# A change to a kernel

A Trainium2 kernel in Tile. Each change is traced through the code before it is run; then its result is given, and at the end why.

## The inputs

From the reference program:

~~~python
D_MODEL = 1024
BATCH = 1
SEQ = 256
DEPTH = 2
GRID_W = 64
CTX_LEN = 256
EPS = 1e-6
CHUNK = 64
F32 = jnp.float32
NA_HEAD_DIM = 64
NA_WIDTH = D_MODEL // 2
NA_HEADS = NA_WIDTH // NA_HEAD_DIM
WIN_ROWS = 8
WIN_COLS = 16
COL_BLOCK = 16
HG_WIDTH = D_MODEL // 2
HG_HEAD_DIM = 128
HG_HEADS = HG_WIDTH // HG_HEAD_DIM
EVEN_IN = 3 * NA_WIDTH + 5 * HG_WIDTH
EVEN_MIX = NA_WIDTH + HG_WIDTH
SSD_INNER = 2 * D_MODEL
SSD_HEAD_DIM = 64
SSD_HEADS = SSD_INNER // SSD_HEAD_DIM
SSD_GROUPS = 4
SSD_STATE = 128
SSD_CONV = 3
SSD_XBC = SSD_INNER + 2 * SSD_GROUPS * SSD_STATE
SSD_IN = SSD_INNER + SSD_XBC + 2 * SSD_HEADS
D_FF = ((8 * D_MODEL // 3 + 127) // 128) * 128
FFN_CONV = 3
N_EVEN = (DEPTH + 1) // 2
N_ODD = DEPTH // 2
kernel_name = 'hybrid_natten_hgrn2_ssd_prefix_dit'
~~~

The reference program's inputs, by name, type and shape:

~~~text
x: float32 [1, 256, 1024]
c: float32 [1, 1024]
ctx: float32 [1, 256, 1024]
c_ctx: float32 [1024]
w_mod: float32 [2, 1024, 6144]
b_mod: float32 [2, 6144]
norm_mix: float32 [2, 1024]
norm_ffn: float32 [2, 1024]
ffn_w_up: float32 [2, 1024, 5632]
ffn_conv_w: float32 [2, 3, 2816]
ffn_conv_b: float32 [2, 2816]
ffn_w_down: float32 [2, 2816, 1024]
hy_w_in: float32 [1, 1024, 4096]
hy_w_out: float32 [1, 1024, 1024]
na_q_gain: float32 [1, 64]
na_k_gain: float32 [1, 64]
na_rpb: float32 [1, 8, 15, 31]
hg_out_gain: float32 [1, 128]
hg_lb_fwd: float32 [3, 512]
hg_lb_bwd: float32 [3, 512]
ssd_w_in: float32 [1, 1024, 5184]
ssd_conv_w: float32 [1, 3, 3072]
ssd_conv_b: float32 [1, 3072]
ssd_dt_bias_fwd: float32 [1, 32]
ssd_dt_bias_bwd: float32 [1, 32]
ssd_a_log_fwd: float32 [1, 32]
ssd_a_log_bwd: float32 [1, 32]
ssd_d: float32 [1, 32]
ssd_norm_gain: float32 [1, 2048]
ssd_w_out: float32 [1, 2048, 1024]
~~~

## The kernel

This version passes the check below. Parts that the changes do not touch are left out, as marked.

~~~python
from contextlib import ExitStack
import numpy as np
import concourse.bass as bass
import concourse.tile as tile
from concourse import mybir
F32 = mybir.dt.float32
F32R = mybir.dt.float32r
I32 = mybir.dt.int32
U8 = mybir.dt.uint8
AF = mybir.ActivationFunctionType
ALU = mybir.AluOpType
AX = mybir.AxisListType
P = 128
T = 512
S = 256
NK = 8
D_FF = 2816
NFF = D_FF // P
FF_CHUNKS = ((0, 8), (8, 7), (15, 7))
EPS = 1e-6
NEG = -1e30
STREAMS = (0, 1)
def cust(ap, off, dims):
    return bass.AP(tensor=ap.tensor, offset=ap.offset + off,
                   ap=[list(ap.ap[0])] + [list(d) for d in dims])
def mod_cols(g, kt):
    if g == 0:
        return kt, 8 + kt
    if g == 2:
        return 24 + kt, 32 + kt
    i = (16 if kt < 4 else 40) + 2 * (kt % 4)
    return i, i + 1
class Net:
    def __init__(self, tc, ctx, ins, out):
        self.tc, self.nc, self.ctx, self.i, self.out = tc, tc.nc, ctx, ins, out
        nc = self.nc
        pool = lambda name, bufs, **kw: ctx.enter_context(tc.tile_pool(name=name, bufs=bufs, **kw))
        self.const = pool("const", 1)
        self.main = pool("main", 1)
        self.w = pool("w", 1)
        self.psA = pool("psA", 3, space=bass.MemoryType.PSUM)
        self.psS = pool("psS", 2, space=bass.MemoryType.PSUM)
        self.psB = pool("psB", 3, space=bass.MemoryType.PSUM)
        self.n = 0
        c = self.const
        def load(name, shape, dt=F32, eng=None):
            t = c.tile(shape, dt, name=f"c_{name}")
            (eng or nc.scalar).dma_start(t, ins[name])
            return t
        self.cc = load("cc", [P, NK, 2], eng=nc.sync)
        self.ident = load("ident", [P, P])
        self.gains = load("gains", [P, 4, NK])
        self.bmod = load("bmod", [P, 2, 48])
        self.h = self.main.tile([P, NK, T], F32, name="h")
        self.ones = c.tile([P, P], F32, name="ones")
        nc.vector.memset(self.ones, 1.0)
        self.eps = c.tile([P, 1], F32, name="eps")
        nc.vector.memset(self.eps, EPS)
        self.modT = c.tile([P, 2, 48, 2], F32, name="modT")
        self.A = c.tile([P, 2, 2, NK, 2], F32, name="A")
        self.pending = []
        s = c.tile([P, NK, 32], F32, name="silu_c")
        nc.vector.memset(s, 0.0)
        nc.scalar.activation(s[:, :, 0:2], self.cc, AF.Silu)
        self.silu_c = s
        self.load = load
    def load_params(self):
        self.small = self.load("small", [P, 32])
        self.fconv = self.load("fconv", [P, 2, NFF, 4])
        self.sconv = self.load("sconv", [P, 24, 4])
    def act_set(self, n, after):
        with self.tc.issue_after(after.ins):
            self.nc.scalar.add_instruction(mybir.InstLoadActFuncSet(
                name=self.nc.get_next_instruction_name(), act_func_set_id=n, engine=mybir.EngineType.Activation,
                ins=[], outs=[]))
    def nm(self, s):
        self.n += 1
        return f"{s}_{self.n}"
    def ps_a(self):
        return self.psA.tile([P, T], F32, tag="a", name=self.nm("a"))
    def ps_s(self):
        return self.psS.tile([P, T], F32, tag="s", name=self.nm("s"))
    def ps_b(self):
        return self.psB.tile([P, T], F32, tag="b", name=self.nm("b"))
    def wsplit(self, src, shape):
        nc = self.nc
        n = shape[1] * shape[2]
        raw = self.w.tile([P, 1024], F32, tag="raw", bufs=5, name=self.nm("raw"))[:, :n]
        nc.sync.dma_start(raw.rearrange("p (a b) -> p a b", a=shape[1]), src)
        hi = self.w.tile([P, 1024], F32R, tag="whi", bufs=4, name=self.nm("whi"))[:, :n]
        lo = self.w.tile([P, 1024], F32R, tag="wlo", bufs=4, name=self.nm("wlo"))[:, :n]
        nc.scalar.copy(hi, raw)
        nc.vector.tensor_tensor(out=lo, in0=raw, in1=hi.bitcast(F32), op=ALU.subtract)
        v = lambda t: t.rearrange("p (a b) -> p a b", a=shape[1])
        return v(hi), v(lo)
    def mm3(self, ps, whi, wlo, xhi, xlo, first, last):
        mm = self.nc.tensor.matmul
        mm(ps, whi, xlo, start=first, stop=False)
        mm(ps, whi, xhi, start=False, stop=False)
        mm(ps, wlo, xhi, start=False, stop=last)
    def proj(self, ps, src, xhi, xlo, k0=0, nk=NK, first=True, last=True, toks=slice(0, T)):
        whi, wlo = self.wsplit(src, [P, nk, P])
        for k in range(nk):
            self.mm3(ps, whi[:, k, :], wlo[:, k, :], xhi[:, k0 + k, toks], xlo[:, k0 + k, toks],
                     first and k == 0, last and k == nk - 1)
    def proj_tm(self, pss, srcs, xhi, xlo, tiles, width):
        kb = 1024 // width
        for b, src in enumerate(srcs):
            whi, wlo = self.wsplit(src, [P, kb, width])
            for kk in range(kb):
                k = b * kb + kk
                for ps, tt in zip(pss, tiles):
                    tok = slice(tt * P, (tt + 1) * P)
                    mm = self.nc.tensor.matmul
                    mm(ps, xhi[:, k, tok], wlo[:, kk, :], start=(k == 0), stop=False)
                    mm(ps, xhi[:, k, tok], whi[:, kk, :], start=False, stop=False)
                    mm(ps, xlo[:, k, tok], whi[:, kk, :], start=False, stop=(k == NK - 1))
    def mod_block(self, l, g, kt, pool=None, bufs=2):
        nc = self.nc
        ps = self.ps_b()
        w = (pool or self.w).tile([P, NK, 2 * P], F32, tag="wm", bufs=bufs, name=self.nm("wm"))
        nc.sync.dma_start(w, self.i["wmod"][l, g, kt])
        for k in range(NK):
            j = k % 4
            nc.tensor.matmul(ps[32 * j:32 * j + 32, :2 * P], self.silu_c[:, k, :], w[:, k, :], start=(k < 4), stop=(k >= 4))
        rows = self.w.tile([P, 2 * P], F32, tag="mrow", bufs=1, name=self.nm("mrow"))
        nc.vector.tensor_copy(rows, ps[:, :2 * P])
        for c in range(2):
            nc.tensor.transpose(ps[:, (2 + c) * P:(3 + c) * P], rows[:, c * P:(c + 1) * P], self.ident)
        i0, i1 = mod_cols(g, kt)
        res = self.w.tile([P, 2, 2], F32, tag="mres", bufs=2, name=self.nm("mres"))
        nc.vector.tensor_reduce(out=res, in_=cust(ps, 2 * P, [[P, 2], [1, 2], [32, 4]]), axis=AX.X, op=ALU.add)
        dst = cust(self.modT[:, l, i0, :], 0, [[(i1 - i0) * 2, 2], [1, 2]])
        bias = cust(self.bmod[:, l, i0:i0 + 1], 0, [[i1 - i0, 2], [0, 2]])
        nc.vector.tensor_tensor(out=dst, in0=res, in1=bias, op=ALU.add)
        if g != 1:
            which = 0 if g == 0 else 1
            nc.vector.tensor_scalar(out=self.A[:, l, which, kt, :], in0=self.modT[:, l, i1, :], scalar1=1.0,
                                    scalar2=self.gains[:, 2 * which + l, kt:kt + 1], op0=ALU.add, op1=ALU.mult)
    def bg(self, n=1):
        for _ in range(n):
            if self.pending:
                self.mod_block(*self.pending.pop(0))
    def mod(self, l, chunk, k, s):
        return self.modT[:, l, chunk * 8 + k, s:s + 1]
    def rsqrt(self, out, ps, n):
        self.nc.scalar.activation(out, ps, AF.Ln, bias=self.eps, scale=1.0 / n)
        self.nc.scalar.activation(out, out, AF.Exp, scale=-0.5)
    def rsqrt_few(self, y, x, n, pool):
        nc = self.nc
        c = y.shape[-1]
        v, t = (pool.tile([P, 4], F32, tag=g, bufs=1, name=self.nm(g))[:, :c] for g in ("rsv", "rst"))
        nc.vector.tensor_scalar(out=v, in0=x, scalar1=1.0 / n, scalar2=EPS, op0=ALU.mult, op1=ALU.add)
        yi = y.bitcast(I32)
        nc.vector.tensor_scalar(out=yi, in0=v.bitcast(I32), scalar1=1, scalar2=None, op0=ALU.logical_shift_right)
        nc.vector.tensor_scalar(out=yi, in0=yi, scalar1=-1.0, scalar2=float(0x5F3759DF), op0=ALU.mult, op1=ALU.add)
        for _ in range(3):
            nc.vector.tensor_tensor(out=t, in0=y, in1=y, op=ALU.mult)
            nc.vector.scalar_tensor_tensor(out=t, in0=t, scalar=-0.5, in1=v, op0=ALU.mult, op1=ALU.mult)
            nc.vector.scalar_tensor_tensor(out=y, in0=t, scalar=1.5, in1=y, op0=ALU.add, op1=ALU.mult)
    def sumsq(self, k, tok):
        nc = self.nc
        n = tok.stop - tok.start
        if k == 0:
            self.acc = self.w.tile([P, T], F32, tag="nacc", bufs=1, name=self.nm("nacc"))[:, :n]
            nc.scalar.activation(self.acc, self.h[:, k, tok], AF.Square)
        else:
            sq = self.w.tile([P, T], F32, tag="nsq", bufs=1, name=self.nm("nsq"))[:, :n]
            nc.scalar.activation(sq, self.h[:, k, tok], AF.Square)
            nc.vector.tensor_tensor(out=self.acc, in0=self.acc, in1=sq, op=ALU.add)
    def norm_r(self, n):
        nc = self.nc
        nt = n // P
        ps = self.ps_b()
        for b in range(nt):
            nc.tensor.matmul(ps[:, b:b + 1], self.acc[:, b * P:(b + 1) * P], self.ones[:, 0:1], start=True, stop=True)
        r = self.w.tile([P, 4], F32, tag="nr", bufs=1, name=self.nm("nr"))[:, :nt]
        self.rsqrt_few(r, ps[:, :nt], 1024, self.w)
        pr = self.ps_b()[:, :n]
        for b in range(nt):
            nc.tensor.matmul(pr[:, b * P:(b + 1) * P], r[:, b:b + 1].to_broadcast([P, P]), self.ident, start=True, stop=True)
        return pr
    def norm_u(self, l, which, k, r, xhi, xlo, streams, pool):
        nc = self.nc
        lo_t = streams[0] * S
        ch_sh = (0, 3)[which]
        t = pool.tile([P, T], F32, tag="nt", bufs=2, name=self.nm("nt"))
        for s in streams:
            tok, rel = slice(s * S, (s + 1) * S), slice(s * S - lo_t, s * S - lo_t + S)
            a, sh = self.A[:, l, which, k, s:s + 1], self.mod(l, ch_sh, k, s)
            nc.vector.scalar_tensor_tensor(out=t[:, rel], in0=self.h[:, k, tok], scalar=a, in1=r[:, rel],
                                           op0=ALU.mult, op1=ALU.mult)
            nc.scalar.activation(xhi[:, k, tok], t[:, rel], AF.Identity, bias=sh)
            nc.vector.scalar_tensor_tensor(out=xlo[:, k, tok], in0=t[:, rel], scalar=sh, in1=xhi[:, k, tok].bitcast(F32),
                                           op0=ALU.add, op1=ALU.subtract)
    def norm_mod(self, l, which, xhi, xlo, streams, pool):
        r = self.norm_r(S * len(streams))
        for k in range(NK):
            self.norm_u(l, which, k, r, xhi, xlo, streams, pool)
    def residual(self, l, chunk, n, ps, streams, final=False):
        for s in streams:
            off = s * S if len(streams) == 2 else 0
            self.nc.vector.scalar_tensor_tensor(
                out=self.h[:, n, s * S:(s + 1) * S], in0=ps[:, off:off + S], scalar=self.mod(l, chunk, n, s),
                in1=self.h[:, n, s * S:(s + 1) * S], op0=ALU.mult, op1=ALU.add)
        if final:
            self.sumsq(n, slice(streams[0] * S, (streams[-1] + 1) * S))
    def split_to(self, hi, lo, src):
        self.nc.scalar.copy(hi, src)
        self.nc.vector.tensor_tensor(out=lo, in0=src, in1=hi.bitcast(F32), op=ALU.subtract)
    def conv3(self, out, ps, cw, nseq):
        nc = self.nc
        nc.scalar.activation(out, ps, AF.Identity, bias=cw[:, 3:4], scale=cw[:, 1:2])
        o = out.rearrange("p (s t) -> p s t", s=nseq)
        a = ps.rearrange("p (s t) -> p s t", s=nseq)
        nc.vector.scalar_tensor_tensor(out=o[:, :, 1:], in0=a[:, :, :S - 1], scalar=cw[:, 0:1], in1=o[:, :, 1:],
                                       op0=ALU.mult, op1=ALU.add)
        nc.vector.scalar_tensor_tensor(out=o[:, :, :S - 1], in0=a[:, :, 1:], scalar=cw[:, 2:3],
                                       in1=o[:, :, :S - 1], op0=ALU.mult, op1=ALU.add)
    def ffn(self, l, streams, xhi, xlo, last):
        nc, tc = self.nc, self.tc
        n = S * len(streams)
        toks = slice(streams[0] * S, (streams[-1] + 1) * S)
        with tc.tile_pool(name=f"ffn{l}", bufs=1) as p:
            self.norm_mod(l, 1, xhi, xlo, streams, p)
            self.bg(4)
            for c, (f0, nf) in enumerate(FF_CHUNKS):
                hh = p.tile([P, NK, n], F32R, tag="hh", name=self.nm("hh"))
                hl = p.tile([P, NK, n], F32R, tag="hl", name=self.nm("hl"))
                for j in range(nf):
# ... lines 231 to 233 left out
                    self.proj(pv, self.i["wup"][l, NFF + f], xhi, xlo, toks=toks)
                    if not last and f % 2 == 1 and f < 8:
                        self.bg()
                    t = p.tile([P, n], F32, tag="t", bufs=2, name=self.nm("t"))
# ... lines 238 to 241 left out
                for m in range(NK):
                    ps = self.ps_a()[:, :n]
                    self.proj(ps, self.i["wdn"][l, m, :, f0:f0 + nf], hh, hl, nk=nf, toks=slice(0, n))
                    self.residual(l, 5, m, ps, streams, not last and c == len(FF_CHUNKS) - 1)
                    if last and c == len(FF_CHUNKS) - 1:
                        nc.scalar.dma_start(self.out[:, m, :], self.h[:, m, S:T])
    def hgrn_consts(self, p):
        nc = self.nc
        x = p.tile([P, 2, 3, 4], F32, name="lbx")
        nc.scalar.dma_start(x, self.i["hg_lb"])
        m = p.tile([P, 2, 4], F32, name="lbm")
        nc.vector.tensor_tensor(out=m, in0=x[:, :, 0], in1=x[:, :, 1], op=ALU.max)
        nc.vector.tensor_tensor(out=m, in0=m, in1=x[:, :, 2], op=ALU.max)
        nc.vector.tensor_tensor(out=x, in0=x, in1=m.unsqueeze(2).to_broadcast([P, 2, 3, 4]), op=ALU.subtract)
        nc.scalar.activation(x, x, AF.Exp)
        o = p.tile([P, 2, 4], F32, name="lbo")
        lb = p.tile([P, 2, 4], F32, name="lb")
        nc.vector.tensor_tensor(out=o, in0=x[:, :, 1], in1=x[:, :, 2], op=ALU.add)
        nc.vector.tensor_tensor(out=m, in0=o, in1=x[:, :, 0], op=ALU.add)
        nc.vector.reciprocal(m, m)
        nc.vector.tensor_tensor(out=lb, in0=x[:, :, 0], in1=m, op=ALU.mult)
        nc.vector.tensor_tensor(out=o, in0=o, in1=m, op=ALU.mult)
        return lb, o
    def hgrn_pair(self, pr, xhi, xlo, p, lb, om, first=None):
        nc = self.nc
# ... lines 267 to 269 left out
        Q = p.tile([P, 2, 2, T], F32, tag="Q", bufs=2, name=self.nm("Q"))
        K = p.tile([P, 2, 2, T], F32, tag="K", bufs=2, name=self.nm("K"))
        f = p.tile([P, 2, 2, T], F32, tag="f", bufs=1, name=self.nm("f"))
        v = p.tile([P, 4, 2, P], F32, tag="v", bufs=2, name=self.nm("v"))
        for kind in range(4):
            for hh in range(2):
                hd = 2 * pr + hh
                if first and 2 * kind + hh < len(first):
                    ps = first[2 * kind + hh]
                else:
                    ps = self.ps_a()
                    self.proj(ps, win[(12, 28, 16, 20)[kind] + hd], xhi, xlo)
                    self.bg()
                if kind == 0:
                    nc.scalar.activation(q[:, hh], ps, AF.Silu)
                elif kind == 1:
                    nc.scalar.activation(gate[:, hh], ps, AF.Silu)
                else:
                    d = kind - 2
                    ff, kk = f[:, 1 - d, hh], K[:, d, hh]
                    nc.scalar.activation(ff, ps, AF.Sigmoid)
                    nc.scalar.activation(kk, ps, AF.Sigmoid, scale=-1.0)
                    nc.vector.tensor_scalar(out=ff, in0=ff, scalar1=om[:, d, hd:hd + 1], scalar2=lb[:, d, hd:hd + 1],
                                            op0=ALU.mult, op1=ALU.add)
                    nc.vector.tensor_scalar(out=kk, in0=kk, scalar1=om[:, d, hd:hd + 1], scalar2=None, op0=ALU.mult)
        pv = [(self.ps_a() if b < 3 else self.ps_s())[:, 0:256] for b in range(4)]
        self.proj_tm(pv, [self.i["wi0"][pr, b] for b in range(2)], xhi, xlo, range(4), 256)
        self.bg(2)
        for tt in range(4):
            nc.scalar.copy(v[:, tt].rearrange("p a b -> p (a b)"), pv[tt])
        att = p.tile([P, 2, 2, 2, S], F32, tag="att", bufs=1, name=self.nm("att"))
        attc = p.tile([P, 8, 32], F32, tag="attc", bufs=1, name=self.nm("attc"))
        blocks = lambda j, nj, t0, nt: cust(att[j:j + nj], t0, [[2 * S, 4], [S + P, 2], [1, nt]])
        flat = lambda t, a: t[:, a].rearrange("p h t -> p (h t)")
        mm = nc.tensor.matmul
        units = [(hh, b) for hh in range(2) for b in range(4)]
        half = lambda t, a, m, h: cust(t[:, a], h * m, [[2 * m, W2 // (2 * m)], [1, m]])
        tot = lambda a, m, h: cust(f[:, a], h * m, [[2 * m, W2 // (2 * m)], [0, m]])
        one = lambda a, m, h: cust(f[:, a], h * m, [[2 * m, W2 // (2 * m)]])
# ... lines 309 to 311 left out
        for m in (0, 1, 2, 4, 8, 16, 32, 64):
            lev = m.bit_length()
            if m < 32:
                kc = p.tile([P, 2, T], F32, tag="kc", bufs=2, name=self.nm("kc"))
# ... lines 316 to 337 left out
            elif m == 32:
# ... lines 339 to 346 left out
                for j in range(4):
                    nc.scalar.copy(blocks(32 * j, 32, 32 * (j ^ 1), 32),
                                   ps[32 * j:32 * j + 32, :256].rearrange("p (a b t) -> p a b t", a=4, b=2))
            else:
                ps = self.ps_b()
                for u, (hh, b) in enumerate(units):
                    for d in (0, 1):
# ... lines 354 to 365 left out
        for hh in range(2):
            ps = self.ps_b()
            for st in STREAMS:
                b0, b1 = slice(st * S, st * S + P), slice(st * S + P, st * S + S)
                o = st * S
                nc.tensor.matmul(ps[:, o:o + P], K[:, 0, hh, b0], Q[:, 1, hh, b1], start=True, stop=True)
                nc.tensor.matmul(ps[:, o + P:o + S], K[:, 1, hh, b1], Q[:, 0, hh, b0], start=True, stop=True)
            nc.scalar.copy(cust(att[:, hh], P, [[2 * S, 2], [1, S]]), ps.rearrange("p (a t) -> p a t", a=2))
        for hh in range(2):
            tf = lambda a, b: f[:, a, hh, b * P:b * P + 1]
            scl = lambda t, s: nc.vector.tensor_scalar(out=t, in0=t, scalar1=s, scalar2=None, op0=ALU.mult)
            scl(Q[:, 1, hh, 3 * P:4 * P], tf(1, 2))
            scl(Q[:, 0, hh, 2 * P:3 * P], tf(0, 3))
            scl(K[:, 0, hh, 0:P], tf(1, 1))
            scl(K[:, 1, hh, P:2 * P], tf(0, 0))
        kT = p.tile([P, 2, 2, 2, P], F32, tag="kT", bufs=1, name=self.nm("kT"))
        Sx = p.tile([P, 2, 2, P], F32, tag="Sx", bufs=1, name=self.nm("Sx"))
        psS = self.ps_b()
        for d in (0, 1):
            ps = self.ps_b()
            for hh in range(2):
                for b in range(2):
                    nc.tensor.transpose(ps[:, (2 * hh + b) * P:(2 * hh + b + 1) * P], K[:, d, hh, b * P:(b + 1) * P],
                                        self.ident)
            nc.scalar.copy(kT[:, d].rearrange("p a b c -> p (a b c)"), ps)
            for hh in range(2):
                for b in range(2):
                    o = (2 * d + hh) * P
                    nc.tensor.matmul(psS[:, o:o + P], kT[:, d, hh, b], v[:, b, hh], start=(b == 0), stop=(b == 1))
        nc.scalar.copy(Sx.rearrange("p a b c -> p (a b c)"), psS)
        for hh in range(2):
            ps = self.ps_b()
            for st in STREAMS:
                o = ps[:, st * S:(st + 1) * S]
                for b in range(2):
                    nc.tensor.matmul(o, v[:, 2 * st + b, hh], att[:, hh, st, b], start=(b == 0),
                                     stop=(b == 1 and st == 0))
                if st == 1:
                    for d in (0, 1):
                        nc.tensor.matmul(o, Sx[:, d, hh], Q[:, 1 - d, hh, S:T], start=False, stop=(d == 1))
            y = self.h[:, 4 + 2 * pr + hh]
            sq = p.tile([P, T], F32, tag="sq", bufs=2, name=self.nm("sq"))
            last = nc.scalar.activation(sq, ps, AF.Square)
            if hh == 0:
                self.act_set(6, last)
            nc.vector.scalar_tensor_tensor(out=y, in0=ps, scalar=self.small[:, 2:3], in1=gate[:, hh],
                                           op0=ALU.mult, op1=ALU.mult)
            pn = self.ps_b()
            nc.tensor.matmul(pn, self.ones, sq, start=True, stop=True)
            self.rsqrt(sq, pn, P)
            nc.vector.tensor_tensor(out=y, in0=y, in1=sq, op=ALU.mult)
    def attention(self, xhi, xlo, mhi, mlo, p):
        nc = self.nc
        win = self.i["win0"]
        qn = p.tile([P, 4, T], F32, name="qn")
        kn = p.tile([P, 4, T], F32, name="kn")
        va = p.tile([P, 4, T], F32, name="va")
        pv = [self.ps_a() if b < 3 else self.ps_s() for b in range(4)]
        self.proj_tm(pv, [self.i["wv0"][b] for b in range(4)], xhi, xlo, range(4), 512)
        self.bg(3)
        for tt in range(4):
            last = nc.scalar.copy(va[:, tt], pv[tt])
        self.act_set(6, last)
        for i in range(4):
            for dst, base, col in ((qn, 0, 0), (kn, 4, 1)):
# ... lines 431 to 433 left out
                sq = p.tile([P, T], F32, tag="sq", bufs=2, name=self.nm("sq"))
                nc.scalar.activation(sq, ps, AF.Square)
                pn = self.ps_b()
                nc.tensor.matmul(pn, self.blk2, sq, start=True, stop=True)
                self.rsqrt(sq, pn, 64)
                nc.vector.scalar_tensor_tensor(out=dst[:, i], in0=ps, scalar=self.qkg[:, col:col + 1], in1=sq,
                                               op0=ALU.mult, op1=ALU.mult)
            for st in (0, 1):
                nkey = 2 if st == 0 else 4
                w = nkey * P
                pTs = []
                for e in range(2):
                    hd, rows = 2 * i + e, slice(64 * e, 64 * e + 64)
                    pT = p.tile([P, 4, S], F32, tag="pT", bufs=3, name=self.nm("pT"))
                    pTs.append(pT)
                    for qt in range(2):
                        ps = self.ps_s()[:, :w]
                        nc.tensor.matmul(ps, qn[rows, i, st * S + qt * P:st * S + (qt + 1) * P], kn[rows, i, :w],
                                         start=True, stop=True)
                        if st == 1:
                            bias = p.tile([P, S], F32, tag="bias", bufs=3, name=self.nm("bias"))
                            nc.sync.dma_start(bias, self.i["bias"][hd, qt])
                            nc.vector.tensor_tensor(out=ps[:, S:], in0=ps[:, S:], in1=bias, op=ALU.add)
                        sm = p.tile([P, 4], F32, tag="sm", bufs=4, name=self.nm("sm"))
                        nc.vector.tensor_reduce(out=sm[:, 0:1], in_=ps, axis=AX.X, op=ALU.max, negate=True)
                        pr = p.tile([P, T], F32, tag="pr", bufs=3, name=self.nm("pr"))[:, :w]
                        nc.scalar.activation(pr, ps, AF.Exp, bias=sm[:, 0:1], accum_out=sm[:, 1:2])
                        nc.vector.reciprocal(sm[:, 2:3], sm[:, 1:2])
                        nc.vector.tensor_scalar(out=pr, in0=pr, scalar1=sm[:, 2:3], scalar2=None, op0=ALU.mult)
                        pt = self.ps_b()[:, :w]
                        for b in range(nkey):
                            nc.tensor.transpose(pt[:, b * P:(b + 1) * P], pr[:, b * P:(b + 1) * P], self.ident)
                        nc.scalar.copy(pT[:, :nkey, qt * P:(qt + 1) * P], pt.rearrange("p (b t) -> p b t", b=nkey))
                po = self.ps_b()
                for b in range(nkey):
                    for e in range(2):
                        hd = 2 * i + e
                        nc.tensor.matmul(po[64 * e:64 * e + 64, :S], va[:, b, hd * 64:(hd + 1) * 64], pTs[e][:, b, :],
                                         start=(b == 0), stop=(b == nkey - 1))
                self.split_to(mhi[:, i, st * S:(st + 1) * S], mlo[:, i, st * S:(st + 1) * S], po[:, :S])
    def hybrid(self, xhi, xlo):
        nc, tc = self.nc, self.tc
        with ExitStack() as es:
            p0 = es.enter_context(tc.tile_pool(name="hy0", bufs=1))
            first = [self.ps_a() if n < 3 else self.ps_s() for n in range(5)]
            with tc.tile_pool(name="nm0", bufs=1) as p:
                for k in range(NK):
                    nc.sync.dma_start(self.h[:, k], self.i["xT"][:, k])
                    self.sumsq(k, slice(0, T))
                r = self.norm_r(T)
                self.mod_block(0, 0, 0, p, 3)
                for k in range(NK):
                    whi, wlo = self.wsplit(self.i["win5"][k], [P, 5, P])
                    if k + 1 < NK:
                        self.mod_block(0, 0, k + 1, p, 3)
                    self.norm_u(0, 0, k, r, xhi, xlo, STREAMS, p)
                    for n in range(5):
                        self.mm3(first[n], whi[:, n], wlo[:, n], xhi[:, k], xlo[:, k], k == 0, k == NK - 1)
            self.load_params()
            self.pending = [(0, 1, k) for k in range(NK)] + [(0, 2, k) for k in range(NK)]
            self.masks = p0.tile([P, 5, 32], U8, name="masks")
            self.id32 = p0.tile([P, 32], F32, name="id32")
            nc.scalar.dma_start(self.id32, self.i["id32"])
            self.blk2 = p0.tile([P, P], F32, name="blk2")
            nc.scalar.dma_start(self.blk2, self.i["blk2"])
            with tc.tile_pool(name="mkw", bufs=1) as p:
                mf = p.tile([P, 5, 32], F32, name="mf")
                nc.scalar.dma_start(mf, self.i["masks"])
                nc.vector.tensor_copy(self.masks, mf)
            lb, om = self.hgrn_consts(p0)
            self.qkg = p0.tile([P, 2], F32, name="qkg")
            nc.vector.tensor_scalar(out=self.qkg[:, 0:1], in0=self.small[:, 0:1], scalar1=0.125, scalar2=None,
                                    op0=ALU.mult)
            nc.vector.tensor_copy(self.qkg[:, 1:2], self.small[:, 1:2])
            with tc.tile_pool(name="hg", bufs=1) as p:
                for pr in range(2):
                    self.hgrn_pair(pr, xhi, xlo, p, lb, om, first if pr == 0 else None)
            p = es.enter_context(tc.tile_pool(name="na", bufs=1))
            mhi = p.tile([P, 4, T], F32R, name="mhi")
            mlo = p.tile([P, 4, T], F32R, name="mlo")
            self.attention(xhi, xlo, mhi, mlo, p)
            for i in range(4, NK):
                self.split_to(xhi[:, i], xlo[:, i], self.h[:, i])
            nc.sync.dma_start(self.h, self.i["xT"])
            self.bg(16)
            self.pending = [(1, g, k) for g in (0, 2, 1) for k in range(NK)]
            for n in range(NK):
                ps = self.ps_a()
                whi, wlo = self.wsplit(self.i["wo0"][n], [P, NK, P])
                for c, k in enumerate((4, 5, 6, 7, 0, 1, 2, 3)):
                    hi, lo = (xhi, xlo) if k >= 4 else (mhi, mlo)
                    self.mm3(ps, whi[:, k], wlo[:, k], hi[:, k], lo[:, k], c == 0, c == 7)
                self.residual(0, 2, n, ps, STREAMS, True)
    def ssd(self, xhi, xlo):
        nc, tc = self.nc, self.tc
        with ExitStack() as es:
            with tc.tile_pool(name="nm1", bufs=1) as pn:
                self.norm_mod(1, 0, xhi, xlo, STREAMS, pn)
            self.bg(4)
            p = es.enter_context(tc.tile_pool(name="dec", bufs=1))
            dec = self.ssd_decays(xhi, xlo, p)
            self.bg(4)
            p = es.enter_context(tc.tile_pool(name="ssd", bufs=1))
            yhi = p.tile([P, 16, S], F32R, name="yhi")
            ylo = p.tile([P, 16, S], F32R, name="ylo")
            for g in range(4):
                self.ssd_group(g, xhi, xlo, p, dec, yhi, ylo)
                self.bg(1)
            for n in range(NK):
                ps = self.ps_a()[:, :S]
                for b in range(2):
                    self.proj(ps, self.i["wo1"][n, b], yhi, ylo, k0=8 * b, first=(b == 0), last=(b == 1),
                              toks=slice(0, S))
                self.residual(1, 2, n, ps, (1,), True)
    def ssd_decays(self, xhi, xlo, p):
        nc, tc = self.nc, self.tc
        d = {}
        keep = lambda name, shape: p.tile(shape, F32, name=name)
        d["cbc"] = nc.dram_tensor("cum_scratch", [2, 2, 32, P], F32, kind="Internal").ap()
# ... lines 553 to 560 left out
        d["maskL"] = p.tile([P, P], U8, name="maskL")
        with tc.tile_pool(name="decw", bufs=1) as q:
            tri = q.tile([P, 6, P], F32, name="tri")
            nc.scalar.dma_start(tri, self.i["tri"])
            nc.vector.tensor_copy(d["maskL"], tri[:, 4, :].bitcast(F32))
            MID_F, MID_B, LE, GE, GT, LT = range(6)
            ps = self.ps_a()
            self.proj(ps, self.i["wdt"], xhi, xlo)
            bias, alog = self.small[:, 3:4], self.small[:, 4:5]
            tl = lambda n: q.tile([P, T], F32, name=n)
            ab, e, l, t, rl = tl("ab"), tl("e"), tl("l"), tl("t"), tl("rl")
            nc.scalar.activation(ab, ps, AF.Abs, bias=bias)
            nc.scalar.activation(rl, ps, AF.Relu, bias=bias)
            nc.scalar.activation(e, ab, AF.Exp, scale=-1.0)
            nc.scalar.activation(l, e, AF.Ln, bias=1.0)
            ts = nc.vector.tensor_scalar
            tt = nc.vector.tensor_tensor
            ts(out=t, in0=e, scalar1=-0.25, scalar2=1.0 / 3, op0=ALU.mult, op1=ALU.add)
            tt(out=t, in0=t, in1=e, op=ALU.mult)
            nc.vector.scalar_tensor_tensor(out=t, in0=t, scalar=-0.5, in1=e, op0=ALU.add, op1=ALU.mult)
            nc.vector.scalar_tensor_tensor(out=t, in0=t, scalar=1.0, in1=e, op0=ALU.add, op1=ALU.mult)
            mk = q.tile([P, T], U8, name="mk")
            ts(out=mk, in0=e, scalar1=1.0 / 64, scalar2=None, op0=ALU.is_lt)
            nc.vector.copy_predicated(l, mk, t)
            tt(out=l, in0=l, in1=rl, op=ALU.add)
            av = q.tile([P, 1], F32, name="av")
            nc.vector.memset(av, 1.0)
            nc.scalar.activation(av[64:P], alog[64:P], AF.Exp)
            ts(out=av[64:P], in0=av[64:P], scalar1=-1.0, scalar2=None, op0=ALU.mult)
            ts(out=l, in0=l, scalar1=av, scalar2=None, op0=ALU.mult)
            pt = self.ps_b()
            for b in range(4):
                nc.tensor.transpose(pt[:, b * P:(b + 1) * P], l[:, b * P:(b + 1) * P], self.ident)
            tok = q.tile([P, 4, 4, 32], F32, name="tokdt")
            nc.vector.tensor_copy(tok.rearrange("p a b c -> p (a b c)"), pt)
            dt = lambda b, dr: tok[:, b, dr, :]
            la = lambda b, dr: tok[:, b, 2 + dr, :]
            mm = nc.tensor.matmul
            pc = self.ps_b()
            for dr in (0, 1):
                for b in (0, 1):
                    o = (dr * 2 + b) * P
                    mm(pc[0:32, o:o + P], la(2 + b, dr), tri[:, (MID_F, MID_B)[dr], :], start=True, stop=True)
            cT = q.tile([32, 4, P], F32, name="cT")
            nc.vector.tensor_copy(cT.rearrange("p a b -> p (a b)"), pc[0:32, :])
            nc.sync.dma_start(d["cbc"].rearrange("d b h t -> h (d b) t"), cT)
            pk = self.ps_b()
            for x in range(4):
                nc.tensor.transpose(pk[:, x * 32:(x + 1) * 32], cT[:, x, :], self.ident[0:32, 0:32])
            ld = q.tile([P, 2, 2, 32], F32, name="ld")
            for dr in (0, 1):
                ts(out=ld[:, dr], in0=tok[:, 2:4, dr, :], scalar1=1e-37, scalar2=None, op0=ALU.max)
            nc.scalar.activation(ld, ld, AF.Ln)
            tt(out=d["alpha"], in0=ld, in1=pk[:, 0:128].rearrange("p (a b c) -> p a b c", a=2, b=2), op=ALU.subtract)
            pe = self.ps_b()
            for dr in (0, 1):
                for b in (0, 1):
                    o = (dr * 2 + b) * 32
                    mm(pe[:, o:o + 32], tri[:, (LE, GE)[dr], :], la(2 + b, dr), start=True, stop=True)
            nc.scalar.activation(d["expc"].rearrange("p a b c -> p (a b c)"), pe[:, 0:128], AF.Exp)
            pw = self.ps_b()
            mm(pw[:, 0:32], tri[:, GT, :], la(2, 0), start=True, stop=True)
            mm(pw[:, 32:64], tri[:, LT, :], la(3, 1), start=True, stop=True)
# ... lines 624 to 628 left out
            tt(out=d["wl"][:, 1], in0=d["wl"][:, 1], in1=dt(3, 1), op=ALU.mult)
            px = self.ps_b()
            mm(px[:, 0:32], tri[:, GT, :], la(0, 0), start=True, stop=False)
            mm(px[:, 0:32], self.ones, la(1, 0), start=False, stop=True)
# ... lines 633 to 637 left out
            for dr in (0, 1):
                tt(out=d["wc"][:, dr], in0=d["wc"][:, dr], in1=tok[:, 0:2, dr, :], op=ALU.mult)
            nc.vector.tensor_copy(d["dtB"], tok[:, 2:4, 1, :])
        return d
    def ssd_group(self, g, xhi, xlo, p, d, yhi, ylo):
        nc = self.nc
        win = self.i["win1"]
        mm = nc.tensor.matmul
        tt = nc.vector.tensor_tensor
        tl = lambda shape, tag, bufs=1: p.tile(shape, F32, tag=tag, bufs=bufs, name=self.nm(tag))
        hs = slice(g * 8, g * 8 + 8)
        xt = tl([P, 4, 4, P], "xt")
        Bt = tl([P, 4, P], "Bt")
        BT = tl([P, T], "BT")
        CT = tl([P, S], "CT")
        for i in range(6):
            idx = (16 + g, 20 + g, *(4 * g + c for c in range(4)))[i]
            n, toks = (S, slice(S, T)) if i == 1 else (T, slice(0, T))
            ps = self.ps_a()[:, :n]
            self.proj(ps, win[idx], xhi, xlo, toks=toks)
# ... lines 658 to 740 left out
    def run(self):
        xhi = self.main.tile([P, NK, T], F32R, name="xhi")
        xlo = self.main.tile([P, NK, T], F32R, name="xlo")
        self.hybrid(xhi, xlo)
        self.ffn(0, STREAMS, xhi, xlo, False)
        self.ssd(xhi, xlo)
        self.ffn(1, (1,), xhi, xlo, True)
# ... lines 748 to 751 left out
    masks = np.stack([((s32 // (2 * m) == t32 // (2 * m)) & (s32 // m != t32 // m)) for m in (1, 2, 4, 8, 16)], 1)
# ... lines 753 to 762 left out
def _bias_index():
    q = np.arange(S)
    r, c = q // 64, q % 64
    dr = r[None, :] - r[:, None] + 7
    dc = c[None, :] - c[:, None] + 15
    start = np.clip(c - 8, 0, 48)[:, None]
    inside = (c[None, :] >= start) & (c[None, :] < start + 16)
    return np.where(inside, dr * 31 + np.clip(dc, 0, 30), 15 * 31)
# ... lines 771 to 812 left out
def kernel(**inputs):
# ... lines 814 to 818 left out
    ins = {k: nc.dram_tensor(f"in_{k}", v.shape, mybir.dt.from_np(v.dtype), kind="ExternalInput").ap()
           for k, v in arrays.items()}
    out = nc.dram_tensor("out_h", (P, NK, S), F32, kind="ExternalOutput").ap()
# ... lines 822 to 827 left out
~~~

## The check

Each version is built for the chip and then run in the instruction-level simulator with its race detector on. The run must end, and the outputs must be finite and agree with the reference within bounds. A version can fail by a data race, a semaphore race, a deadlock, NaN or inf, wrong values, a read of memory that it has not written, or a refusal by the build. The simulator fills memory that was never written with NaN and refuses most reads of bytes that still belong to an earlier tile. Tile gives a tile its slot at its first write; tiles of one tag take their slots in the order in which the code first writes them, while other ready work may be reordered; a deadlock over slots is found when the kernel is built. The race detector takes semaphore waits and drains, with what follows from them, as order. Queue order serves between TensorE's matmuls and transposes, except in the row-tile case below; on another engine it does not order a compute instruction's write after an earlier compute instruction's read, whatever the distance. It also counts as data races, when nothing orders them, two engines on one PSUM bank and 32-partition quadrant, reads included; two matmuls from different row tiles of one tiling mode into one bank and quadrant; and two Pool instructions in which different Q7 cores both read or both write the same 16 partitions, the cores being counted from each operand's start partition. A wait on an engine's compute instruction covers its earlier compute instructions. Most reads of SBUF or PSUM bytes last written under another tensor's name are refused, padding included.

## Change 1, to the kernel above

~~~diff
--- before.py
+++ after.py
@@ -20,6 +20,7 @@
 EPS = 1e-6
 NEG = -1e30
 STREAMS = (0, 1)
+BATCH = 4
 def cust(ap, off, dims):
     return bass.AP(tensor=ap.tensor, offset=ap.offset + off,
                    ap=[list(ap.ap[0])] + [list(d) for d in dims])
@@ -59,9 +60,9 @@
         self.modT = c.tile([P, 2, 48, 2], F32, name="modT")
         self.A = c.tile([P, 2, 2, NK, 2], F32, name="A")
         self.pending = []
-        s = c.tile([P, NK, 32], F32, name="silu_c")
+        s = c.tile([P, NK, 38], F32, name="silu_c")
         nc.vector.memset(s, 0.0)
-        nc.scalar.activation(s[:, :, 0:2], self.cc, AF.Silu)
+        nc.scalar.activation(s[:, :, 6:8], self.cc, AF.Silu)
         self.silu_c = s
         self.load = load
     def load_params(self):
@@ -115,28 +116,37 @@
                     mm(ps, xhi[:, k, tok], wlo[:, kk, :], start=(k == 0), stop=False)
                     mm(ps, xhi[:, k, tok], whi[:, kk, :], start=False, stop=False)
                     mm(ps, xlo[:, k, tok], whi[:, kk, :], start=False, stop=(k == NK - 1))
-    def mod_block(self, l, g, kt, pool=None, bufs=2):
-        nc = self.nc
-        ps = self.ps_b()
+    def mod_block(self, l, g, k0, n, m, pool=None, bufs=2):
+        nc = self.nc
+        if m == 0:
+            self.mps = self.ps_b()
+        ps = self.mps
         w = (pool or self.w).tile([P, NK, 2 * P], F32, tag="wm", bufs=bufs, name=self.nm("wm"))
-        nc.sync.dma_start(w, self.i["wmod"][l, g, kt])
+        nc.sync.dma_start(w, self.i["wmod"][l, g, k0 + m])
         for k in range(NK):
             j = k % 4
-            nc.tensor.matmul(ps[32 * j:32 * j + 32, :2 * P], self.silu_c[:, k, :], w[:, k, :], start=(k < 4), stop=(k >= 4))
+            nc.tensor.matmul(ps[32 * j:32 * j + 32, :2 * P], self.silu_c[:, k, 6 - 2 * m:38 - 2 * m], w[:, k, :],
+                             start=(m == 0 and k < 4), stop=(m == n - 1 and k >= 4))
+        if m < n - 1:
+            return
         rows = self.w.tile([P, 2 * P], F32, tag="mrow", bufs=1, name=self.nm("mrow"))
         nc.vector.tensor_copy(rows, ps[:, :2 * P])
         for c in range(2):
             nc.tensor.transpose(ps[:, (2 + c) * P:(3 + c) * P], rows[:, c * P:(c + 1) * P], self.ident)
-        i0, i1 = mod_cols(g, kt)
-        res = self.w.tile([P, 2, 2], F32, tag="mres", bufs=2, name=self.nm("mres"))
-        nc.vector.tensor_reduce(out=res, in_=cust(ps, 2 * P, [[P, 2], [1, 2], [32, 4]]), axis=AX.X, op=ALU.add)
-        dst = cust(self.modT[:, l, i0, :], 0, [[(i1 - i0) * 2, 2], [1, 2]])
-        bias = cust(self.bmod[:, l, i0:i0 + 1], 0, [[i1 - i0, 2], [0, 2]])
-        nc.vector.tensor_tensor(out=dst, in0=res, in1=bias, op=ALU.add)
+        i0, i1 = mod_cols(g, k0)
+        dc, dm = i1 - i0, 2 if g == 1 else 1
+        res = self.w.tile([P, 2, 8], F32, tag="mres", bufs=2, name=self.nm("mres"))[:, :, :2 * n]
+        nc.vector.tensor_reduce(out=res, in_=cust(ps, 2 * P, [[P, 2], [1, 2 * n], [32, 4]]), axis=AX.X, op=ALU.add)
+        dst = cust(self.modT[:, l, i0, :], 0, [[2 * dc, 2], [2 * dm, n], [1, 2]])
+        bias = cust(self.bmod[:, l, i0:i0 + 1], 0, [[dc, 2], [dm, n], [0, 2]])
+        nc.vector.tensor_tensor(out=dst, in0=res.rearrange("p c (m s) -> p c m s", s=2), in1=bias, op=ALU.add)
         if g != 1:
             which = 0 if g == 0 else 1
-            nc.vector.tensor_scalar(out=self.A[:, l, which, kt, :], in0=self.modT[:, l, i1, :], scalar1=1.0,
-                                    scalar2=self.gains[:, 2 * which + l, kt:kt + 1], op0=ALU.add, op1=ALU.mult)
+            nc.vector.scalar_tensor_tensor(
+                out=self.A[:, l, which, k0:k0 + n, :], in0=self.modT[:, l, i1:i1 + n, :], scalar=1.0,
+                in1=cust(self.gains[:, 2 * which + l, k0:k0 + 1], 0, [[1, n], [0, 2]]), op0=ALU.add, op1=ALU.mult)
+    def queue(self, l, groups, size):
+        self.pending += [(l, g, k0, size, m) for g in groups for k0 in range(0, NK, size) for m in range(size)]
     def bg(self, n=1):
         for _ in range(n):
             if self.pending:
@@ -158,16 +168,16 @@
             nc.vector.tensor_tensor(out=t, in0=y, in1=y, op=ALU.mult)
             nc.vector.scalar_tensor_tensor(out=t, in0=t, scalar=-0.5, in1=v, op0=ALU.mult, op1=ALU.mult)
             nc.vector.scalar_tensor_tensor(out=y, in0=t, scalar=1.5, in1=y, op0=ALU.add, op1=ALU.mult)
-    def sumsq(self, k, tok):
+    def sumsq(self, k, tok, pool=None):
         nc = self.nc
         n = tok.stop - tok.start
         if k == 0:
             self.acc = self.w.tile([P, T], F32, tag="nacc", bufs=1, name=self.nm("nacc"))[:, :n]
-            nc.scalar.activation(self.acc, self.h[:, k, tok], AF.Square)
-        else:
-            sq = self.w.tile([P, T], F32, tag="nsq", bufs=1, name=self.nm("nsq"))[:, :n]
-            nc.scalar.activation(sq, self.h[:, k, tok], AF.Square)
-            nc.vector.tensor_tensor(out=self.acc, in0=self.acc, in1=sq, op=ALU.add)
+            return nc.scalar.activation(self.acc, self.h[:, k, tok], AF.Square)
+        sq = (pool or self.w).tile([P, T], F32, tag="nsq", bufs=2 if pool else 1, name=self.nm("nsq"))[:, :n]
+        last = nc.scalar.activation(sq, self.h[:, k, tok], AF.Square)
+        nc.vector.tensor_tensor(out=self.acc, in0=self.acc, in1=sq, op=ALU.add)
+        return last
     def norm_r(self, n):
         nc = self.nc
         nt = n // P
@@ -478,29 +488,33 @@
             first = [self.ps_a() if n < 3 else self.ps_s() for n in range(5)]
             with tc.tile_pool(name="nm0", bufs=1) as p:
                 for k in range(NK):
-                    nc.sync.dma_start(self.h[:, k], self.i["xT"][:, k])
-                    self.sumsq(k, slice(0, T))
+                    if k % 2 == 0:
+                        nc.sync.dma_start(self.h[:, k:k + 2], self.i["xT"][:, k:k + 2])
+                    last = self.sumsq(k, slice(0, T), p)
+                for m in range(2):
+                    self.mod_block(0, 0, m, 1, 0, p, 5)
                 r = self.norm_r(T)
-                self.mod_block(0, 0, 0, p, 3)
+                mods = [(0, 0, k0, n, m) for k0, n in ((2, 2), (4, 2), (6, 2)) for m in range(n)]
                 for k in range(NK):
                     whi, wlo = self.wsplit(self.i["win5"][k], [P, 5, P])
-                    if k + 1 < NK:
-                        self.mod_block(0, 0, k + 1, p, 3)
+                    for a in mods[k:k + 1]:
+                        self.mod_block(*a, p, 5)
                     self.norm_u(0, 0, k, r, xhi, xlo, STREAMS, p)
                     for n in range(5):
                         self.mm3(first[n], whi[:, n], wlo[:, n], xhi[:, k], xlo[:, k], k == 0, k == NK - 1)
-            self.load_params()
-            self.pending = [(0, 1, k) for k in range(NK)] + [(0, 2, k) for k in range(NK)]
-            self.masks = p0.tile([P, 5, 32], U8, name="masks")
-            self.id32 = p0.tile([P, 32], F32, name="id32")
-            nc.scalar.dma_start(self.id32, self.i["id32"])
-            self.blk2 = p0.tile([P, P], F32, name="blk2")
-            nc.scalar.dma_start(self.blk2, self.i["blk2"])
-            with tc.tile_pool(name="mkw", bufs=1) as p:
-                mf = p.tile([P, 5, 32], F32, name="mf")
-                nc.scalar.dma_start(mf, self.i["masks"])
-                nc.vector.tensor_copy(self.masks, mf)
-            lb, om = self.hgrn_consts(p0)
+            self.queue(0, (1, 2), BATCH)
+            with tc.issue_after(last.ins):
+                self.load_params()
+                self.masks = p0.tile([P, 5, 32], U8, name="masks")
+                self.id32 = p0.tile([P, 32], F32, name="id32")
+                nc.scalar.dma_start(self.id32, self.i["id32"])
+                self.blk2 = p0.tile([P, P], F32, name="blk2")
+                nc.scalar.dma_start(self.blk2, self.i["blk2"])
+                with tc.tile_pool(name="mkw", bufs=1) as p:
+                    mf = p.tile([P, 5, 32], F32, name="mf")
+                    nc.scalar.dma_start(mf, self.i["masks"])
+                    nc.vector.tensor_copy(self.masks, mf)
+                lb, om = self.hgrn_consts(p0)
             self.qkg = p0.tile([P, 2], F32, name="qkg")
             nc.vector.tensor_scalar(out=self.qkg[:, 0:1], in0=self.small[:, 0:1], scalar1=0.125, scalar2=None,
                                     op0=ALU.mult)
@@ -516,7 +530,7 @@
                 self.split_to(xhi[:, i], xlo[:, i], self.h[:, i])
             nc.sync.dma_start(self.h, self.i["xT"])
             self.bg(16)
-            self.pending = [(1, g, k) for g in (0, 2, 1) for k in range(NK)]
+            self.queue(1, (0, 2, 1), BATCH)
             for n in range(NK):
                 ps = self.ps_a()
                 whi, wlo = self.wsplit(self.i["wo0"][n], [P, NK, P])
~~~

### Trace

1. Hunks in order.
 - `BATCH = 4` is new.
 - `silu_c` grows to `[P, NK, 38]`, and the Silu goes to columns 6:8.
 - `mod_block` takes `k0, n, m`, keeps one psB tile in `self.mps`, and widens `mres` to `[P,2,8]`. The A write becomes `scalar_tensor_tensor`. `queue` is new.
 - `sumsq` gains a pool, two `nsq` buffers there, and a return value.
 - `hybrid`: h loads go in pairs, `wm` gets 5 buffers in nm0, mod blocks go in groups, and constant loads sit in `issue_after(last.ins)`.
 - Pending lists are built by `queue`.

2. Stationary window: `self.silu_c[:, k, 6 - 2 * m:38 - 2 * m]`.
 - m=0 reads 6:38, so the two Silu columns are at positions 0,1.
 - m=1 reads 4:36, positions 2,3. m=3 reads 0:32, positions 6,7.
 - Every window is 32 wide and inside 38. `nc.vector.memset(s, 0.0)` covers all other columns, so rows that belong to another m receive finite zero products.

3. Do the accumulation flags survive four members?
 - `start=(m == 0 and k < 4)` fires once per quadrant j=0..3 at m=0. All later matmuls add.
 - The Trainium skill's PSUM page states that `first_mm` clears the bank only on the quadrants written, so k=1's start on quadrant 1 leaves quadrant 0's bits alone.
 - The transposes write columns 256:512 of that bank and may clear its bits, but only after `if m < n - 1: return` has been passed, when columns 0:256 are complete and copied to `rows`. No sum is lost.
 - All four column tiles use K=128, so no second row tile appears.

4. Reduction indices.
 - After the transposes, free index 32j+r holds member r//2, stream r%2.
 - `[[P, 2], [1, 2 * n], [32, 4]]` sums over j for r in 0..2n-1; at n=4 the highest index is 7+96=103, below 128. `res` is sliced to 2n, so nothing unwritten is read.
 - The `p c (m s)` view gives [P,2,n,2], the shape of `dst` and `bias`.

5. Destination columns against `mod_cols`.
 - g=0, k0=4: i0=4, i1=12, dc=8, dm=1, giving 4..7 and 12..15. This agrees.
 - g=1, k0=0: i0=16, dc=1, dm=2, giving 16+c+2m, so m=3 gives 22,23. At k0=4 the base is 40 and the last pair is 46,47. A batch of four never straddles the jump from 16 to 40.
 - g=2: 24+k and 32+k.
 - The bias uses the same steps without the factor 2.
 - Free dims are three at most, as in the subtraction in `hgrn_consts`.

6. A: old form (modT+1)*gains per k. New form: in0 `modT[:, l, i1:i1+n, :]` as [P,n,2], in1 gains with `[[1, n], [0, 2]]`. The value is the same; all operands are SBUF fp32 from partition 0, so the start quadrants agree.

7. Are `A` and `modT` ready for each `norm_u` in nm0?
 - Before the loop: kt 0 and 1.
 - k=0 issues (2,2,0). k=1 issues (2,2,1), which finishes kt 2,3 before norm_u(2).
 - k=3 finishes 4,5. k=5 finishes 6,7. k=6 and k=7 find an empty slice `mods[k:k+1]`.
 - Each read has its producer earlier in the code.

8. Slots of psB in nm0.
 - Tiles in order: mod0, mod1, norm `ps`, `pr` (held until norm_u(7)), then three group tiles. Live at most: `pr`, one mps, and a third slot free.
 - Would a strict rotation put the last group tile on `pr`'s slot? In the old order `pr` was followed by seven mod tiles while it stayed live, which strict rotation could not have served in a passing kernel. Slots come from a free pool, and three suffice.

9. An open mps outside nm0 is the new danger.
 - Pending for l=0 is 16. In pair 0, `first` covers 2*kind+hh of 0..4, so bg runs for 5, 6 and 7, then `bg(2)`: 5 members. Group 2 stays open with m=0 through the pair-0 body.
 - Pair 1: 8+2=10, total 15, so group 4 is open with three members through that body.
 - Attention's `bg(3)` closes it and finds nothing more.

10. With mps open two psB slots remain. Printed users:
 - the K·Q block holds one `ps` at a time;
 - `psS` plus `ps` is exactly two. For d=1 the new `ps` waits for the kT copy of d=0, which depends on nothing later;
 - the tail holds `ps` and `pn`; hh=1's `ps` waits for the release of hh=0's `ps`, which needs only the square and the y product;
 - the printed m=32 and m=64 branches show one `ps`.
 Lines 316 to 337, 339 to 346 and 354 to 365 are left out; whether some level holds three psB tiles cannot be read.

11. Layer 1: 24 entries.
 - ffn(0): `bg(4)` closes one group; f=1,3,5,7 close the second. So all g=0 is ready before `norm_mod(1, 0, ...)`.
 - Two `bg(4)` in ssd finish g=2. Four `bg(1)` give entries 16..19, columns 16..23, before `residual(1, 2, ...)`.
 - ffn(1)'s `bg(4)` gives columns 40..47 before chunk 5.
 - mps is open during groups 1 to 3 of `ssd_group`, most of whose lines are left out, as are ffn lines 231 to 233.

12. Call arity: `self.mod_block(*self.pending.pop(0))` passes five values, l, g, k0, size, m. `mod_block(*a, p, 5)` adds pool and bufs. `self.mps` is set at m=0 of every group, and no group starts inside another, since nm0 ends closed and both queues are multiples of four.

13. h loading: k=0,2,4,6 load h[:, k:k+2], so `sumsq` at k=7 reads bytes written by k=6's DMA. `last` is the k=7 Square activation.

14. `issue_after(last.ins)`: could the edge form a cycle? The ScalarE-queue loads and the Exp in `hgrn_consts` now follow a Square that needs only h and an `nsq` slot. Neither `h` nor that Square needs `small`, `id32`, `masks` or `blk2`. `small` is read later, at `qkg`. No cycle.

15. Space in KiB: main 48; w about 74 (raw 20, whi 16, wlo 16, wm 16, small tags about 6); const about 6; nm0 now wm 40, nt 4, nsq 4. The total is about 177 with hy0, against about 208. The growth of 20 fits.

16. `wm` slots: members before the last return early, yet their matmuls are traced, so each buffer is released after its own eight matmuls. Two buffers in `w` suffice, because a group does not keep its weights.

17. Weighing. Flags, windows, indices and readiness agree on all printed trips. The riskiest new access is the PSUM tile `self.mps`, kept live across other psB users. Its closing line is `nc.tensor.matmul(ps[32 * j:...], ..., start=(m == 0 and k < 4), ...)` together with a printed demand of at most two other tiles. The residual risk is a slot deadlock in the unprinted level, SSD or ffn lines. The forecast is a pass.

Verdict before the run: it passes the check (chance of passing: 82 in 100).

### Result

The version passed the check.

## Why change 1 passed

A near version read memory that it had not written, or went out of bounds:

~~~text
RuntimeError: Attempt to read data for sbuf tensor A_87 (id: 14) accessed memory that's uninitialized
~~~

From that version to this one (the hunks that bear on the fault; 2 others are left out):

~~~diff
--- before.py
+++ after.py
@@ -489,10 +489,11 @@
             with tc.tile_pool(name="nm0", bufs=1) as p:
                 for k in range(NK):
-                    nc.sync.dma_start(self.h[:, k], self.i["xT"][:, k])
-                    self.sumsq(k, slice(0, T))
+                    if k % 2 == 0:
+                        nc.sync.dma_start(self.h[:, k:k + 2], self.i["xT"][:, k:k + 2])
+                    last = self.sumsq(k, slice(0, T), p)
                 for m in range(2):
                     self.mod_block(0, 0, m, 1, 0, p, 5)
                 r = self.norm_r(T)
-                mods = [(0, 0, k0, n, m) for k0, n in ((2, 2), (4, 4)) for m in range(n)]
+                mods = [(0, 0, k0, n, m) for k0, n in ((2, 2), (4, 2), (6, 2)) for m in range(n)]
                 for k in range(NK):
                     whi, wlo = self.wsplit(self.i["win5"][k], [P, 5, P])
~~~

The easiest place to break was the readiness of `self.A` in the first norm. Each trip runs the entry in `mods[k:k+1]`, if there is one (k=0 to k=5), and then `self.norm_u(0, 0, k, ...)`. A group writes `modT` and `A` only with its last member, because of `if m < n - 1: return`.

The line that keeps this right is `((2, 2), (4, 2), (6, 2))`. Blocks 0 and 1 are made before the loop. The pairs close at k=1, k=3 and k=5, before the first reads of blocks 2, 4 and 6.

The near version had `((2, 2), (4, 4))`. Its group of four takes k=2 to k=5 and writes `A` for blocks 4 to 7 only at k=5, while `norm_u` at k=4 comes earlier in the code and reads block 4. The message names exactly this: a read of the uninitialized tensor `A_87`. That k=4 is the trip is deduced from the code; the message does not print it. The deciding rule, no read of unwritten memory, comes from the message and the stated check.

`BATCH = 4` is safe later, since printed `bg` calls finish each group before its first reader. The PSUM sums hold because each quadrant gets a start only at m=0, as the Trainium skill's PSUM page requires.

The trace in hindsight. The forecast was right, and step 7 decided it by walking the group closings against `norm_u`. Step 8 is false in "followed by seven mod tiles": the old code made one block after `norm_r(T)` and seven in the loop, so eight. Its conclusion stands. Step 17 ranks `self.mps` as riskiest; the near run shows that the readiness of `A`, closed in step 7, was at least as exposed. Step 10 rested partly on left-out level code, and step 11 left out `ssd_group` and ffn lines; the pass settles those slot doubts for the build, and settles nothing about a chip.

To carry over. When per-block results are batched so that only the last member writes them, list the trip at which each group closes and compare it with the first trip that reads any of its blocks.
